# A change to a kernel

A Trainium2 kernel in raw Bass for eight cores. Each change is traced through the code before it is run; then its result is given, and at the end why.

## The inputs

From the reference program:

~~~python
D_MODEL = 1024
BATCH = 8
SEQ = 2048
DEPTH = 2
SG_WIDTH = D_MODEL // 2
SG_CHUNK = 128
SG_GROUPS = 4
CV_WIDTH = D_MODEL // 2
CV_KERNEL = 31
HEAD_DIM = 64
N_Q_HEADS = D_MODEL // 2 // HEAD_DIM
N_KV_HEADS = N_Q_HEADS // 4
Q_WIDTH = N_Q_HEADS * HEAD_DIM
KV_WIDTH = N_KV_HEADS * HEAD_DIM
WINDOW = 128
ROPE_THETA = 10000.0
SC_WIDTH = D_MODEL // 2
SC_KERNEL = 3
N_BRANCH = 4
BRANCH_WIDTH = D_MODEL // 2
D_FF = -(-8 * D_MODEL // (3 * 256)) * 256
EPS = 1e-6
_PROJ_WIDTHS = (2 * SG_WIDTH, 2 * CV_WIDTH, Q_WIDTH, KV_WIDTH, KV_WIDTH, 3 * SC_WIDTH, N_BRANCH * D_MODEL)
PROJ_WIDTH = sum(_PROJ_WIDTHS)
PROJ_SPLITS = tuple(sum(_PROJ_WIDTHS[:i + 1]) for i in range(len(_PROJ_WIDTHS) - 1))
kernel_name = "hybrid_gated_four_mixer_block"
def setup_inputs(seed: int = 0) -> dict:
    key = jax.random.key(seed)
    ks = jax.random.split(key, 24)
    f32 = jnp.float32
    nrm = lambda k, shape, scale: jax.random.normal(k, shape, f32) * scale
    gain = lambda k, shape: 1.0 + 0.02 * jax.random.normal(k, shape, f32)
    return {
        "x": nrm(ks[0], (BATCH, SEQ, D_MODEL), 1.0),
        "norm_mix": gain(ks[1], (DEPTH, D_MODEL)),
        "w_in": nrm(ks[2], (DEPTH, D_MODEL, PROJ_WIDTH), D_MODEL ** -0.5),
        "sg_ln_g": gain(ks[3], (DEPTH, SG_WIDTH)),
        "sg_ln_b": nrm(ks[4], (DEPTH, SG_WIDTH), 0.02),
        "sg_w": nrm(ks[5], (DEPTH, SG_GROUPS, SG_CHUNK, SG_CHUNK), SG_CHUNK ** -0.5),
        "sg_b": 1.0 + nrm(ks[6], (DEPTH, SG_GROUPS, SG_CHUNK), 0.1),
        "cv_w": nrm(ks[7], (DEPTH, CV_KERNEL, CV_WIDTH), CV_KERNEL ** -0.5),
        "cv_b": nrm(ks[8], (DEPTH, CV_WIDTH), 0.02),
        "cv_ln_g": gain(ks[9], (DEPTH, CV_WIDTH)),
        "cv_ln_b": nrm(ks[10], (DEPTH, CV_WIDTH), 0.02),
        "attn_sinks": nrm(ks[11], (DEPTH, N_Q_HEADS), 1.0),
        "sc_w": nrm(ks[12], (DEPTH, SC_KERNEL, SC_WIDTH), SC_KERNEL ** -0.5),
        "w_branch": nrm(ks[13], (DEPTH, N_BRANCH, BRANCH_WIDTH, D_MODEL), BRANCH_WIDTH ** -0.5),
        "w_out": nrm(ks[14], (DEPTH, D_MODEL, D_MODEL), 0.5 * D_MODEL ** -0.5),
        "norm_ffn": gain(ks[15], (DEPTH, D_MODEL)),
        "w_gate_up": nrm(ks[16], (DEPTH, D_MODEL, 2 * D_FF), D_MODEL ** -0.5),
        "w_down": nrm(ks[17], (DEPTH, D_FF, D_MODEL), D_FF ** -0.5),
        "norm_final": gain(ks[18], (D_MODEL,)),
    }
~~~

## The kernel

This version passes the check below. Parts that the changes do not touch are left out, as marked.

~~~python
import contextlib
import itertools
import numpy as np
import concourse.bass as bass
import concourse.mybir as mybir
from concourse.bass_utils import run_bass_kernel_spmd
F32 = mybir.dt.float32
BF16 = mybir.dt.bfloat16
AF = mybir.ActivationFunctionType
ALU = mybir.AluOpType
AX = mybir.AxisListType
_DSZ = {F32: 4, BF16: 2}
D = 1024
S = 2048
NB = 512
HT = 1024
NH = S // HT
DFF = 2816
EPS = 1e-6
PW = 8448
class View:
    __slots__ = ("ap", "regs")
    def __init__(self, ap, regs):
        self.ap = ap
        self.regs = regs
class _Op:
    __slots__ = ("eng", "fn", "waits", "seq", "sig", "dma", "dcnt", "clock")
class Prog:
    ENGS = ("pe", "act", "dve", "pool", "sp")
    def __init__(self, nc):
        self.nc = nc
        self.ops = []
        self.hist = {}
        self.seq = {e: 0 for e in self.ENGS}
        self.last_clock = {e: {} for e in self.ENGS}
        self.dma_cnt = {}
# ... lines 37 to 73 stand in the diff
        op.fn = fn
        op.dma = dma
        op.sig = False
        idx = len(self.ops)
        self.seq[eng] += 1
# ... lines 79 to 85 stand in the diff
                tv = d.dcnt
            else:
                tk = ("eng", d.eng)
                tv = d.seq
                if d.eng == eng:
                    if eng == "pe":
                        continue
                    tv = max(tv, op.seq - 4)
                    while self.ops[self.eng_ops[eng][tv - 1]].dma is not None:
                        tv -= 1
                    if clock.get(tk, 0) >= d.seq:
                        continue
            if clock.get(tk, 0) >= tv:
                continue
            if need.get(tk, 0) < tv:
                need[tk] = tv
            for k, v in d.clock.items():
                if clock.get(k, 0) < v:
                    clock[k] = v
            clock[tk] = max(clock.get(tk, 0), tv)
        op.waits = need
        self.last_clock[eng] = clock
        c2 = dict(clock)
        if dma is not None:
            self.dma_cnt[dma] = self.dma_cnt.get(dma, 0) + 1
            op.dcnt = self.dma_cnt[dma]
        else:
            op.dcnt = 0
            c2[("eng", eng)] = op.seq
        op.clock = c2
        self.ops.append(op)
        self.eng_ops[eng].append(idx)
        self._record(idx, rr, ww)
        return idx
    def emit(self, sems, dma_sems):
        nc = self.nc
        engobj = {"pe": nc.tensor, "act": nc.scalar, "dve": nc.vector, "pool": nc.gpsimd, "sp": nc.sync}
        for op in self.ops:
            for (kind, key), v in op.waits.items():
                if kind == "eng":
                    self.ops[self.eng_ops[key][v - 1]].sig = True
        sigcount = {}
        for e in self.ENGS:
            c = 0
            arr = []
            for oi in self.eng_ops[e]:
                if self.ops[oi].sig:
                    c += 1
                arr.append(c)
            sigcount[e] = arr
        nw = 0
        for op in self.ops:
            eo = engobj[op.eng]
            for (kind, key), v in op.waits.items():
                if kind == "eng":
                    eo.wait_ge(sems[key], sigcount[key][v - 1])
                else:
                    eo.wait_ge(dma_sems[key], 16 * v)
                nw += 1
            ins = op.fn()
            if op.dma is not None:
                ins.then_inc(dma_sems[op.dma], 16)
            elif op.sig:
                ins.then_inc(sems[op.eng], 1)
        return nw
def emit_all(P, nc, final_keys=()):
    with contextlib.ExitStack() as st:
        sems = {e: st.enter_context(nc.semaphore("s_" + e)) for e in P.ENGS}
        dsems = {k: st.enter_context(nc.semaphore("d_" + str(k))) for k in P.dma_cnt}
        nw = P.emit(sems, dsems)
        for k in final_keys:
            nc.sync.wait_ge(dsems[k], 16 * P.dma_cnt[k])
    return nw
def push(h, x):
    h.append(x)
    i = len(h) - 1
    while i and x < h[(i - 1) // 2]:
        h[i] = h[(i - 1) // 2]
        i = (i - 1) // 2
# ... lines 165 to 181 left out
class Pool:
    def __init__(self, key, base, off, slot, n, name, fifo=False, keep=0):
# ... lines 184 to 186 left out
        self.key = key
        self.base = base
        self.off = off
        self.slot = slot
# ... lines 191 to 197 left out
    def older(self, tile):
        while self.tiles[self.first].slot is not None:
            self.first += 1
        c = 0
        for t in itertools.islice(self.tiles, self.first, None):
            if t is tile or c >= self.keep:
                break
            if t.slot is None:
                c += t.nslots
        return min(c, self.keep)
    def find(self, tile):
        k = tile.nslots
        free = self.n - sum(self.busy)
        if free < k or free < k + self.older(tile):
# ... lines 212 to 228 left out
class Tile:
    count = itertools.count()
    def __init__(self, shape, dtype, key=None, base=None, off=None, pool=None):
        self.shape = tuple(shape)
        self.dtype = dtype
        self.esz = _DSZ[dtype]
        st = [1] * len(shape)
        for i in range(len(shape) - 2, -1, -1):
            st[i] = st[i + 1] * shape[i + 1]
        self.strides = st
        self.nbytes = int(np.prod(shape)) * self.esz
        self.pool = pool
        self.slot = None
        self.nslots = 1
        self.key = key
        self.off = off
        self.full = None
        self.users = 0
        if pool is None:
            self.lkey = key
            self.place(base, off)
        else:
            self.lkey = ("t", next(Tile.count))
            self.off = 0
            self.key = pool.key
            self.nslots = -(-self.nbytes // pool.slot)
            pool.tiles.append(self)
            if pool.fifo:
                self.turn = pool.made
                pool.made += 1
    def place(self, base, off):
        self.off = off
        a = base[:, off // 4:(off + self.nbytes + 3) // 4]
        if self.dtype != F32:
            a = a.bitcast(self.dtype)
        if len(self.shape) > 1:
            names = " ".join("d%d" % i for i in range(len(self.shape)))
            kw = {"d%d" % i: int(s) for i, s in enumerate(self.shape)}
            a = a.rearrange("p (%s) -> p %s" % (names, names), **kw)
        self.full = a
    def spans(self, fk):
        rng = []
        for d, k in enumerate(fk):
            if isinstance(k, int):
                rng.append((k, k + 1))
            else:
                lo = 0 if k.start is None else k.start
                hi = self.shape[d] if k.stop is None else k.stop
                assert 0 <= lo < hi <= self.shape[d], (self.shape, fk)
                rng.append((lo, hi))
        t = len(rng) - 1
        while t > 0 and rng[t] == (0, self.shape[t]):
            t -= 1
        out = []
        for idx in itertools.product(*[range(lo, hi) for lo, hi in rng[:t]]):
            b = sum(i * s for i, s in zip(idx, self.strides[:t]))
            out.append(((b + rng[t][0] * self.strides[t]) * self.esz, (b + rng[t][1] * self.strides[t]) * self.esz))
        return out
    def __getitem__(self, key):
        if not isinstance(key, tuple):
            key = (key,)
        fk = tuple(key[1:]) + (slice(None),) * (len(self.shape) - (len(key) - 1))
        return Ref(self, key[0], fk, None)
    def all(self):
        return self[:]
class Ref:
    __slots__ = ("tile", "pk", "fk", "post", "sp")
    def __init__(self, tile, pk, fk, post):
        self.tile = tile
        self.pk = pk
        self.fk = fk
        self.post = post
        self.sp = tile.spans(fk)
    def re(self, fn):
        old = self.post
        return Ref(self.tile, self.pk, self.fk, fn if old is None else (lambda a: fn(old(a))))
    @property
# ... lines 306 to 321 stand in the diff
    __slots__ = ("eng", "parts", "cost", "occ", "prio", "when", "idx", "npred", "succ", "tiles", "table", "load", "dma", "nbytes",
                 "reserve", "start", "end")
class Planner:
    LAT = 0.2
    def __init__(self):
        self.tasks = []
        self.hist = {}
        self.now = 0.0
    def add(self, eng, parts, cost, occ=None, table=None, dma=None, nbytes=0, reserve=0, shift=0.0):
        t = Task()
        t.eng = eng
        t.parts = parts
        t.cost = cost
        t.occ = cost if occ is None else occ
        t.prio = self.now + shift
        t.when = self.now
        t.idx = len(self.tasks)
        t.table = table
        t.load = None
        t.dma = dma
        t.nbytes = nbytes
        t.reserve = reserve
        t.succ = []
        rr = []
        ww = []
        tiles = {}
        for (_, reads, writes) in parts:
# ... lines 349 to 355 stand in the diff
                    tiles[id(r.tile)] = r.tile
# ... lines 357 to 363 stand in the diff
                    tiles[id(r.tile)] = r.tile
# ... lines 365 to 384 stand in the diff
        t.tiles = list(tiles.values())
        for x in t.tiles:
            x.users += 1
        self.tasks.append(t)
        return t
    def run(self, dma_rate, dma_lat, table_cost, table_slack, ahead):
        engs = ("pe", "act", "dve", "pool", "sp")
        ready = {e: [] for e in engs}
        free = {e: 0.0 for e in engs}
        for t in self.tasks:
            if t.npred == 0:
                push(ready[t.eng], (t.prio, t.idx))
        events = []
        now = 0.0
        dma_free = 0.0
        table = [None]
        left = len(self.tasks)
        order = []
        seq = itertools.count()
        done = [False] * len(self.tasks)
        front = [0]
        def can(t):
            while front[0] + 1 < len(done) and (done[front[0]] or self.tasks[front[0]].dma is not None):
                front[0] += 1
            late = t.prio > self.tasks[front[0]].when + ahead
            for x in t.tiles:
                if x.slot is None:
                    if late and not x.pool.fifo:
                        return False
                    if x.pool.fifo and x.pool.given != x.turn:
                        return False
                    if x.pool.find(x) is None:
                        return False
            return True
        def pick(e):
            h = ready[e]
            if not h:
                return None
            popped = []
            best = None
            lim = 40
            while h and lim:
                lim -= 1
                c = pop(h)
                popped.append(c)
                t = self.tasks[c[1]]
                if best is not None and c[0] >= best[0]:
                    break
                if not can(t):
                    continue
                sc = c[0]
                if e == "act" and t.table is not None and table[0] not in t.table:
                    sc += table_slack
                if best is None or sc < best[0]:
                    best = (sc, c)
                if sc == c[0]:
                    break
            for c in popped:
                if best is None or c is not best[1]:
                    push(h, c)
            return None if best is None else self.tasks[best[1][1]]
        while left:
            for e in engs:
                while free[e] <= now + 1e-9:
                    t = pick(e)
                    if t is None:
                        break
                    for x in t.tiles:
                        if x.slot is None:
                            p = x.pool
                            s = p.find(x)
                            assert s is not None
                            x.slot = s
                            for k in range(x.nslots):
                                p.busy[s + k] = True
                            if p.fifo:
                                p.given += 1
                            x.place(p.base, p.off + s * p.slot)
                    extra = 0.0
                    if e == "act" and t.table is not None and table[0] not in t.table:
                        table[0] = t.load = t.table[0]
                        extra = table_cost
# ... lines 467 to 475 stand in the diff
                    push(events, (t.end, next(seq), t))
            nxt = [free[e] for e in engs if free[e] > now + 1e-9 and ready[e]]
            if events:
                nxt.append(events[0][0])
            assert nxt, ("stuck", now, left, [(e, [(self.tasks[i].prio, self.tasks[i].parts[0][0]) for _, i in sorted(ready[e])[:3]]) for e in engs])
            now = max(now, min(nxt))
            while events and events[0][0] <= now + 1e-9:
                _, _, t = pop(events)
                left -= 1
                done[t.idx] = True
                for x in t.tiles:
                    x.users -= 1
                    if x.users == 0:
                        for k in range(x.nslots):
                            x.pool.busy[x.slot + k] = False
                            x.pool.free_at[x.slot + k] = now
                for s in t.succ:
                    s.npred -= 1
                    if s.npred == 0:
                        push(ready[s.eng], (s.prio, s.idx))
        self.span = now
        return order
SM_NMIX, SM_NFFN, SM_SGG, SM_SGB, SM_CVB, SM_CVG, SM_CVLB, SM_SINK, SM_SCW, SM_CVW, SM_N = 0, 8, 16, 20, 24, 28, 32, 36, 44, 56, 180
CP_N = 624
C_ID, C_M01, C_NF, C_ROT, C_HOT, C_BAND, C_N = 0, 128, 256, 264, 392, 456, 648
FIRST = (0, 3, 1)
def _win_perm():
    p = []
    p += list(range(512, 1024))
    p += list(range(0, 512))
    for c in range(4):
        p += list(range(1024 + c * 128, 1024 + (c + 1) * 128))
        p += list(range(1536 + c * 128, 1536 + (c + 1) * 128))
    for j in range(4):
        for hq in (j, 4 + j):
            p += [2048 + hq * 64 + d for d in range(64)]
    p += list(range(2560, 2688))
    p += list(range(2688, 2816))
    for c in range(4):
        p += list(range(3328 + c * 128, 3328 + (c + 1) * 128))
        p += list(range(3840 + c * 128, 3840 + (c + 1) * 128))
        p += list(range(2816 + c * 128, 2816 + (c + 1) * 128))
    for j in range(8):
        for n in FIRST:
            p += list(range(4352 + n * 1024 + j * 128, 4352 + n * 1024 + (j + 1) * 128))
    p += list(range(4352 + 2048, 4352 + 3072))
    assert len(p) == PW
    return np.array(p, dtype=np.int64)
WIN_GROUPS = [512] * 5 + [256] + [384] * 12 + [512] * 2
WIN_OFF = [int(x) for x in np.cumsum([0] + WIN_GROUPS[:-1])]
def _rows(w):
    k, n = w.shape
    return w.reshape(k // 128, 128, n).transpose(1, 0, 2)
def _host_layout(inp, layers):
    f = np.float32
    perm = _win_perm()
    win, wbr, wout, wgu, wdn = [], [], [], [], []
    for l in layers:
        wl = inp["w_in"][l][:, perm]
        slots = []
        for i, (o, g) in enumerate(zip(WIN_OFF, WIN_GROUPS)):
            for part in (range(0, g, 256) if i in (2, 3) else (0,)):
                slots.append(_rows(wl[:, o + part:o + (part + 256 if i in (2, 3) else g)]).reshape(128, -1))
        win.append(np.concatenate(slots, axis=1))
        b = inp["w_branch"][l].transpose(1, 0, 2).reshape(4, 128, 4, 8, 128)
        heads = inp["w_branch"][l][2].reshape(2, 2, 2, 64, 1024).transpose(0, 2, 1, 3, 4).reshape(4, 128, 8, 128)
        b = b.transpose(1, 3, 0, 2, 4)
        wbr.append(np.concatenate([b[:, :, :, FIRST].reshape(128, 8 * 1536), heads.transpose(1, 2, 0, 3).reshape(128, 8 * 512)], axis=1))
        wo = inp["w_out"][l]
        wout.append(np.concatenate([_rows(wo[:, g * 512:(g + 1) * 512]).reshape(128, 4096) for g in range(2)], axis=1))
        gu = []
        for g in range(11):
            cols = []
            for fch in (2 * g, 2 * g + 1):
                cols += list(range(fch * 128, (fch + 1) * 128)) + list(range(DFF + fch * 128, DFF + (fch + 1) * 128))
            gu.append(_rows(inp["w_gate_up"][l][:, cols]).reshape(128, 4096))
        wgu.append(np.concatenate(gu, axis=1))
# ... lines 553 to 614 left out
def build_program(nl=2):
# ... lines 616 to 639 left out
    def fixed(shape, dtype, at=None):
# ... lines 641 to 644 left out
        assert at + n <= SBN, (at, n)
        return Tile(shape, dtype, "sb", sb, at)
    def pool(slot, n, name, fifo=False, keep=0):
        p = Pool("sb", sb, cur[0], slot, n, name, fifo, keep)
        cur[0] += slot * n
        assert cur[0] <= SBN, (name, cur[0])
# ... lines 651 to 656 left out
    rotb = fixed([128], BF16)
# ... lines 658 to 670 left out
    vhat = fixed([8, 512], BF16, xcur.off + 16384)
    uT = fixed([4, HT], BF16, xcur.off + 24576)
# ... lines 673 to 679 left out
    ROPE = [[fixed([HT], F32, o + i * 4096) for i in range(2)] for o in (xcur.off, R1 + 8192)]
    PU = [fixed([2, 2, 192], BF16, mergedT.off + r * 1536) for r in range(4)]
    PT = [fixed([6, 128], BF16, mergedT.off + 6144 + r * 1536) for r in range(4)]
    VP = [fixed([9, 128], BF16, mergedT.off + 12288 + r * 2304) for r in range(2)]
# ... lines 684 to 686 left out
    yCp = fixed([4, HT], BF16, xcur.off + 8192)
# ... lines 688 to 695 left out
    KA = [[fixed([3648], BF16, XN[i].off + r * 7296) for r in range(2)] for i in range(2)]
    xs0 = fixed([8, NB], F32, R1)
    cstage = fixed([C_N], F32, yC.off)
    convp = fixed([CP_N], F32, yC.off + 4096)
# ... lines 700 to 706 left out
    def bank(shape=(512,), dtype=F32):
        return Tile(shape, dtype, pool=p_ps)
    def f32t(shape=(512,)):
        return Tile(shape, F32, pool=p_f)
    def bft(shape=(512,)):
        return Tile(shape, BF16, pool=p_h)
# ... lines 713 to 717 left out
    def mmp(o, l, r, start, stop):
        return ((lambda: nc.tensor.matmul(o.ap, lhsT=l.ap, rhs=r.ap, start=start, stop=stop)), [l, r], [o])
# ... lines 720 to 722 left out
    def pe(parts, cols, reserve=1, shift=0.0):
        c = sum(max(n, 150) * PE_COL + 0.003 for n in cols)
        PL.add("pe", parts, c + 0.2, c, reserve=reserve, shift=shift)
# ... lines 726 to 728 left out
    def act(o, i, func, bias=None, scale=None, accum=None, shift=0.0, marks=()):
# ... lines 730 to 750 left out
        PL.add("act", [(go, rd, wr)], c, c - 0.07, table=TABLE.get(func), shift=shift)
    def acopy(o, i, shift=0.0):
        c = 0.19 + nel(i) / 1200
        PL.add("act", [((lambda: nc.scalar.copy(out=o.ap, in_=i.ap)), [i], [o])], c, c - 0.07, shift=shift)
    def vec(eng, o, n, mk, rd, rate=1.0, shift=0.0, base=0.16):
# ... lines 756 to 759 left out
        PL.add(eng, [(mk, rd, [o])], c, c - 0.05, shift=shift)
    def tt(o, a, b, op, eng="dve", shift=0.0):
        eo = nc.vector if eng == "dve" else nc.gpsimd
        vec(eng, o, nel(a), lambda: eo.tensor_tensor(out=o.ap, in0=a.ap, in1=b.ap, op=op), [a, b], shift=shift)
    def ts(o, i, s1, op0, s2=None, op1=None, eng="dve", rate=1.0, shift=0.0):
# ... lines 765 to 772 left out
        vec(eng, o, nel(i), go, rd, rate, shift=shift)
    def stt(o, a, sc, b, op0, op1, shift=0.0):
        rd = [a, b] + ([sc] if isinstance(sc, Ref) else [])
        vec("dve", o, nel(a), lambda: nc.vector.scalar_tensor_tensor(
            out=o.ap, in0=a.ap, scalar=(sc.ap if isinstance(sc, Ref) else sc), in1=b.ap, op0=op0, op1=op1), rd,
            shift=shift, base=0.2)
    def cp(eng, o, i, shift=0.0):
        eo = nc.vector if eng == "dve" else nc.gpsimd
        vec(eng, o, nel(i), lambda: eo.tensor_copy(out=o.ap, in_=i.ap), [i], 1.0 if isps(i) else 2.0, shift=shift)
# ... lines 782 to 784 left out
    def dma(eng, o_ap, i_ap, rd, wr, key, nbytes, shift=0.0, occ=0.1):
        eo = nc.sync if eng == "sp" else nc.gpsimd
        def go():
            o = o_ap.ap if isinstance(o_ap, Ref) else o_ap
            i = i_ap.ap if isinstance(i_ap, Ref) else i_ap
            return eo.dma_start(out=o, in_=i)
        PL.add(eng, [(go, rd, wr)], 0.1, 0.9 if eng == "pool" else occ, dma=key, nbytes=nbytes, shift=shift)
    def load_w(src, n, after=()):
        t = Tile([n], BF16, pool=p_w)
        dma("pool", t.all(), src, list(after), [t.all()], lambda: "w%d" % t.slot, 128 * n * 4, shift=-60.0)
        return t
    def w3(t, off, kc, w):
        def at(k, lo, hi):
            b = off + k * w
            return t[:, b + lo:b + hi]
# ... lines 800 to 803 left out
    def group(dst, at, c, rhs, nk=8):
        return [mmp(dst, at(k, c * 128, (c + 1) * 128), rhs(k), k == 0, k == nk - 1) for k in range(nk)]
    def stat_rstd(stat, n_inv, rs=None, shift=0.0):
        if rs is None:
            rs = f32t()
        act(rs.all(), stat, AF.Ln, bias=epst.all(), scale=n_inv, shift=shift)
        act(rs.all(), rs.all(), AF.Exp, scale=-0.5, shift=shift)
        return rs
    def setup():
        dma("sp", smalls[0].all(), small_d[0], [], [smalls[0].all()], "small0", 128 * SM_N * 4)
        dma("sp", cstage.all(), consts_d, [], [cstage.all()], "c0", 128 * C_N * 4)
        dma("sp", convp.all(), convp_d, [], [convp.all()], "cp", 128 * CP_N * 4)
        for l in range(1, nl):
            dma("sp", smalls[l].all(), small_d[l], [], [smalls[l].all()], "small%d" % l, 128 * SM_N * 4)
        cp("dve", identb.all(), cstage[:, C_ID:C_ID + 128])
        cp("dve", rotb.all(), cstage[:, C_ROT:C_ROT + 128])
# ... lines 820 to 830 left out
    def layer_setup(l):
# ... lines 832 to 834 left out
        dma("sp", sw.all().re(lambda a: a.rearrange("p g t -> p (g t)")), sgw_d[l], [], [sw.all()], "sgw%d" % l, 128 * 2048)
        dma("sp", sbt.all().re(lambda a: a.rearrange("p g t -> p (g t)")), sgb_d[l], [], [sbt.all()], "sgb%d" % l, 128 * 2048)
        mk = m01b.all().re(lambda a: a.rearrange("p (o t) -> p o t", o=1).to_broadcast([128, 4, 128]))
        tt(wtril.all(), sw.all(), mk, ALU.mult)
        b = bank()
        pe([mmp(b.all(), onesb.all(), wtril.all().re(lambda a: a.rearrange("p g t -> p (g t)")), True, True)], [512])
        for g in range(4):
            stt(T1[:, g, :], b[:, g * 128:(g + 1) * 128], sm[:, SM_SGB + g:SM_SGB + g + 1], sbt[:, g, :], ALU.mult, ALU.add)
    class Adder:
# ... lines 844 to 850 left out
        def mm(self, s, start, stop):
            pe([mmp(self.stat.all(), onesb.all(), s, start, stop)], [self.cols], reserve=0)
        def square(self, x, marks=()):
            s = bft((self.cols,))
# ... lines 855 to 861 left out
            elif i < n - 1:
                a = bft((self.cols,)) if i == n - 2 else (f32t((self.cols,)) if i == 1 else self.acc)
# ... lines 864 to 868 left out
    def norm1_unit(H, b):
# ... lines 870 to 873 left out
        buf = xs0 if H == 0 and b == 1 else xs
        def load():
            step = 2 if H == 0 else 8
            for k in range(0, 8, step):
                src = (x_d if l == 0 else xm_d)[k * 128:(k + step) * 128, t0:t0 + NB].rearrange("(kc p) t -> p kc t", p=128)
                rd = [] if l == 0 else [Mark("xm", (h * 8 + j) * 10, (h * 8 + j) * 10 + 10) for j in range(8)]
                if H == 0 and b == 1:
                    rd = [W0["cf0"][:, 0:2048]]
                dma("sp", buf[:, k:k + step, :], src, rd, [buf[:, k:k + step, :]],
                    "xs%d%d" % (b, k) if H == 0 else "xs", 128 * step * NB * 4, shift=-20.0)
        def go():
            stat = bank()
            add = Adder(stat, 8, NB, "dve" if H else None)
            for k in range(8):
                add.square(buf[:, k, :])
            rs = stat_rstd(stat.all(), 1.0 / D)
            for k in range(8):
                stt(xn[:, k, b * NB:(b + 1) * NB], buf[:, k, :], sm[:, SM_NMIX + k:SM_NMIX + k + 1], rs.all(), ALU.mult, ALU.mult)
        return load, go
    W0 = {}
    def half(H, T):
        l, h = divmod(H, NH)
        first = (h == 0)
        sm = smalls[l]
        xn = XN[H % 2]
        t0 = h * HT
        W = W0 if H == 0 else {}
        def wl(name, src, n, after=()):
            W[name] = load_w(src, n, after)
        def wl_parts(name, src, n, after):
            t = W[name] = Tile([n], BF16, pool=p_w)
            for i in range(2):
                cs = slice(i * n // 2, (i + 1) * n // 2)
                dma("pool", t[:, cs], src[:, cs], list(after), [t[:, cs]], "%s%d" % (name, i), 64 * n * 4, shift=-60.0)
        def win(g):
            o = WIN_OFF[g] * 8
            return win_d[l][:, o:o + 8 * WIN_GROUPS[g]], 8 * WIN_GROUPS[g]
        def xr(b):
            return lambda k: xn[:, k, b * NB:(b + 1) * NB]
        def hist():
            if first:
                return
            put_k(khist[:, 0:128], 0, 2)
            cp("pool", V[:, 0, :], V[:, 8, :])
            for r in range(2):
                rows = slice(r * 64, r * 64 + 64)
                cp("dve", VP[r][rows, 0, :], V[rows, 0, :])
        ka = KA[(H + 1) % 2]
        def fills_k():
            for r in range(2):
                o = ka[r].all().re(lambda a: a.rearrange("p (b t) -> p b t", b=19))
                i = bandb.all().re(lambda a: a.rearrange("p (b t) -> p b t", b=1).to_broadcast([128, 19, 192]))
                vec("dve", o, 3648, lambda o=o, i=i: nc.vector.tensor_copy(out=o.ap, in_=i.ap), [i], 2.0)
        def fills():
            for r in range(2):
                o = qa[r].all().re(lambda a: a.rearrange("p a b g t -> p (a b g) t"))
                i = hotb.all().re(lambda a: a.rearrange("p (b t) -> p b t", b=1).to_broadcast([128, 64, 64]))
                vec("dve", o, 4096, lambda o=o, i=i: nc.vector.tensor_copy(out=o.ap, in_=i.ap), [i], 2.0)
        def fill_values():
            for t in VP:
                mset(t.all(), 0.0, "pool")
        def put_k(src, b0, nb):
            for r in range(2):
                rows = slice(r * 64, r * 64 + 64)
                o = ka[r][rows, b0 * 192:(b0 + nb) * 192].re(lambda a: a.rearrange("p (b r t) -> p b r t", r=3, t=64))
                i = Ref(src.tile, rows, src.fk, lambda a: a.rearrange("p (b r t) -> p b r t", r=1, t=64).to_broadcast([64, nb, 3, 64]))
                vec("dve", o, nb * 192, lambda o=o, i=i: nc.vector.tensor_copy(out=o.ap, in_=i.ap), [i], 2.0)
        cosT, sinT = ROPE[1 if H else 0]
        def ropes():
            dep = [] if H else [W0["cf1"].all()]
            dma("sp", cosT.all(), rope_d[0][:, t0:t0 + HT], dep, [cosT.all()], "cos", 128 * HT * 4, shift=-10.0)
            dma("sp", sinT.all(), rope_d[1][:, t0:t0 + HT], dep, [sinT.all()], "sin", 128 * HT * 4, shift=-10.0)
        def rope(at, c, b, dst):
            cs = slice(b * NB, (b + 1) * NB)
            q = bank()
# ... lines 949 to 956 stand in the diff
            tt(c2.all(), r.all(), sinT[:, cs], ALU.mult)
            tt(dst, a.all(), c2.all(), ALU.add, eng="pool")
        def q_unit(j, b):
            qt = bft()
            rope(w3(W["q"], 0, 8, 512), j, b, qt.all())
            for k in range(2):
                rows = slice(k * 64, k * 64 + 64)
                o, i = qa[k][rows, j // 2, b * 8:(b + 1) * 8, j % 2, :], qt[rows].re(lambda a: a.rearrange("p (b t) -> p b t", t=64))
                if H == 0 and k:
                    acopy(o, i)
                else:
                    cp("dve", o, i)
        def k_unit(b):
            kt = bft()
            rope(w3(W["kv"], 0, 8, 256), 0, b, kt.all())
            put_k(kt[:, 0:512], 2 + b * 8, 8)
            if b == 1:
                cp("dve", khist.all(), kt[:, 384:512])
        def v_unit(b):
            at = w3(W["kv"], 0, 8, 256)
            p = bank((4, 128))
            parts = []
            for ti in range(4):
                o = b * NB + ti * 128
                parts += [mmp(p[:, ti, :], xn[:, k, o:o + 128], at(k, 128, 256), k == 0, k == 7) for k in range(8)]
            pe(parts, [128] * 32)
            acopy(V[:, 1 + b * 4:5 + b * 4, :], p.all())
            for r in range(2):
                rows = slice(r * 64, r * 64 + 64)
                acopy(VP[r][rows, 1 + b * 4:5 + b * 4, :], p[rows, :, :])
        att = {}
        def att_a(t):
            n, hh = divmod(t, 2)
            lone = first and n == 0
            nks = (64, 128) if lone else (192, 192)
            los = (128, 64) if lone else (0, 0)
            A = lambda lo, hi: ast[:, t % 6, lo:hi]
            scs = []
            for e in range(2):
                i, nk = n * 2 + e, nks[e]
                nr = nk // 64
                sc = bank((2, nk))
                scs.append(sc)
                k0 = i * 192 + (3 - nr) * 256
                kv = ka[hh][:, k0:k0 + nr * 256].re(lambda a, nr=nr: a.rearrange("p (r c) -> p r c", r=nr)[:, :, 0:64])
                pe([mmp(sc[:, p, :], qa[hh][:, p, i, :, :].re(lambda a: a.rearrange("p g t -> p (g t)")), kv, True, True) for p in range(2)],
                   [nk] * 2, reserve=1)
                vec("dve", A(2 * e, 2 * e + 2), 2 * nk, lambda e=e, sc=sc: nc.vector.tensor_reduce(
                    out=A(2 * e, 2 * e + 2).ap, in_=sc.all().ap, axis=AX.X, op=ALU.max), [sc.all()])
            stt(A(4, 8), A(0, 4), -0.125, nsinks[l][:, hh * 4:hh * 4 + 4], ALU.mult, ALU.min)
            tt(A(12, 16), A(4, 8), sm[:, SM_SINK + hh * 4:SM_SINK + hh * 4 + 4], ALU.add)
            pu = PU[t % 4]
            for e in range(2):
                for p in range(2):
                    g = e * 2 + p
                    act(pu[:, p, e, los[e]:los[e] + nks[e]], scs[e][:, p, :], AF.Exp, bias=A(4 + g, 5 + g), scale=0.125, accum=A(8 + g, 9 + g))
            act(A(16, 20), A(12, 16), AF.Exp)
            tt(A(20, 24), A(8, 12), A(16, 20), ALU.add)
            vec("dve", A(24, 28), 32, lambda: nc.vector.reciprocal(out=A(24, 28).ap, in_=A(20, 24).ap), [A(20, 24)])
            for g in range(4):
                x = pu[:, g % 2, g // 2, los[g // 2]:los[g // 2] + nks[g // 2]]
                ts(x, x, A(24 + g, 25 + g), ALU.mult, rate=4.0)
            att[t] = (n, hh, lone)
        def att_b(t):
            n, hh, lone = att[t]
            pu = PU[t % 4]
            p = bank((6, 128), BF16)
            todo = [(pr, s) for s in range(1 if lone else 0, 3) for pr in range(2)]
            def src(pr, s):
                return pu[:, pr, :, :].re(lambda a, s=s: a.rearrange("p e t -> p (e t)")[:, s * 128:s * 128 + 128])
            if lone:
                for pr in range(2):
                    mset(pu[:, pr, 1, 0:64], 0.0)
            pe([trp(p[:, 2 * s + pr, :], src(pr, s)) for pr, s in todo], [128] * len(todo), reserve=0)
            pt = PT[t % 4]
            s0 = 2 if lone else 0
            acopy(pt[:, s0:6, :], p[:, s0:6, :])
        def att_c(t):
# ... lines 1035 to 1037 left out
            o = bank((2, 2, 64))
            parts = []
            for e in range(2):
# ... lines 1041 to 1044 left out
                for i, (v, s) in enumerate(terms):
                    for pr in range(2):
                        rows = slice(pr * 64, pr * 64 + 64)
                        parts.append(mmp(o[rows, e, :, :].re(lambda a: a.rearrange("p g t -> p (g t)")),
                                         v, pt[:, 2 * s + pr, :], i == 0, i == len(terms) - 1))
            pe(parts, [128] * len(parts), reserve=0)
            y = yAt[:, hh * 2:hh * 2 + 2, n * 128:(n + 1) * 128].re(lambda a: a.rearrange("p g (e t) -> p e g t", e=2))
            acopy(y, o.all())
        def gv_unit(ti):
            at = w3(W["gv"], 0, 8, 512)
            p = bank()
            pe([mmp(p.all(), xn[:, k, ti * 128:(ti + 1) * 128], at(k, 0, 512), k == 0, k == 7) for k in range(8)], [512] * 8)
            vg = f32t()
            act(vg.all(), p.all(), AF.Gelu)
            g = lambda lo, hi: gst[:, ti, lo:hi]
# ... lines 1060 to 1065 left out
        def u_unit(c, b):
            p = bank()
            pe(group(p.all(), w3(W["u"], 0, 8, 512), c, xr(b)), [512] * 8)
            act(uT[:, c, b * NB:(b + 1) * NB], p.all(), AF.Gelu)
        def mix_unit(g, b):
            p = bank((4, 128))
            pe([mmp(p[:, i, :], vhat[:, b * 4 + i, g * 128:(g + 1) * 128], wtril[:, g, :], True, True) for i in range(4)], [128] * 4)
# ... lines 1073 to 1076 left out
        def sc_unit(c, b):
            at = w3(W["sc%d" % c], 0, 8, 384)
            pcg, ph, pbg = bank(), bank(), bank()
# ... lines 1080 to 1104 left out
        def glu_unit(c, b):
            at = w3(W["cf%d" % (c // 2)], c % 2 * 2048, 8, 256)
            pa, pg = bank(), bank()
# ... lines 1108 to 1117 left out
            if b == 1:
                dma("sp", cin_d[c].rearrange("a p m -> p a m"), YP[:, c, :, :], [YP[:, c, :, :]], [Mark("ci", c, c + 1)], "ci%d" % c, 128 * 2112, occ=0.6)
                for p in range(4):
                    dma("sp", YS[32 * p:32 * p + 32, c * 4:c * 4 + 4, :], cin_d[c, p].rearrange("(g t) m -> t g m", g=4), [Mark("ci", c, c + 1)],
                        [Mark("ys", c * 4 + p, c * 4 + p + 1)], "ys%d" % c, 32 * 2112, occ=0.6)
# ... lines 1123 to 1139 left out
        def conv_pe(c):
            for h2 in range(2):
                p = bank((2, 256))
                parts = []
                for i in range(2):
                    n = c * 4 + h2 * 2 + i
                    for dd in range(9):
                        fn, rd, wr = mmp(p[:, i, :], MD[c % 2][:, (h2 * 2 + i) * 9 + dd, :], YS[:, n, dd:dd + 256], dd == 0, dd == 8)
# ... lines 1148 to 1153 left out
            dma("sp", cout_d[c].rearrange("g p m -> p g m"), OS[c % 2].all(), [OS[c % 2].all()], [Mark("co", c, c + 1)], "co%d" % c, 128 * 2048, occ=0.6)
            for g in range(4):
                o = yCp[32 * g:32 * g + 32, c, :].re(lambda a: a.rearrange("t (q m) -> t q m", q=4))
                dma("sp", o, cout_d[c, g].rearrange("(q t) m -> t q m", q=4), [Mark("co", c, c + 1)], [Mark("yc", c * 16 + g * 4, c * 16 + g * 4 + 4)], "yc%d" % c,
                    32 * 2048, occ=0.6)
# ... lines 1159 to 1166 left out
        def cln_unit(b):
            cs = slice(b * NB, (b + 1) * NB)
            src = yC if H else yCp
            b1, b2 = bank(), bank()
            parts = [mmp(b1.all(), onesb.all(), src[:, c, cs], c == 0, c == 3) for c in range(4)]
# ... lines 1172 to 1192 left out
        def merge_one(wg, go_, gw, c, wb, bo, bw, y, cs, b):
            pg, pb = bank(), bank()
            pe(group(pg.all(), w3(wg, go_, 8, gw), c, xr(b)), [512] * 8)
            pe([mmp(pb.all(), wb[:, bo + kc * bw:bo + kc * bw + 128], y[:, kc, cs], kc == 0, kc == 3) for kc in range(4)], [512] * 4)
# ... lines 1197 to 1216 left out
        def load_x(j, c0, n):
            src = (x_d if l == 0 else xm_d)[j * 128:(j + 1) * 128, t0 + c0:t0 + c0 + n]
            rd = [] if l == 0 else [Mark("xm", (h * 8 + j) * 10, (h * 8 + j) * 10 + 10)]
            dma("sp", xcur[:, j, c0:c0 + n], src, rd, [xcur[:, j, c0:c0 + n]], "xc%d%d" % (j, c0), 128 * n * 4)
        n2 = {}
        adds = {}
        def square_acc(key, j, c0, n):
            if j == 0:
                n2[(key, c0)] = bank((n,))
                adds[(key, c0)] = Adder(n2[(key, c0)], 8, n, "dve" if key == "f" or H == 3 else "pool")
            adds[(key, c0)].square(xcur[:, j, c0:c0 + n])
        def wout_unit(j, b):
            p = bank()
# ... lines 1230 to 1233 left out
        def norm2_unit(b):
            cs = slice(b * NB, (b + 1) * NB)
            rs = stat_rstd(n2[("f", b * NB)].all(), 1.0 / D, shift=-16.0)
            for k in range(8):
                stt(xn[:, k, cs], xcur[:, k, cs], sm[:, SM_NFFN + k:SM_NFFN + k + 1], rs.all(), ALU.mult, ALU.mult)
        def up_unit(f, b):
            at = w3(W["gu%d" % (f // 2)], 0, 8, 512)
            pg, pu_ = bank(), bank()
# ... lines 1242 to 1246 left out
        def down_unit(j, c0, n):
            p = bank((n,))
            cs = slice(c0, c0 + n)
            w = W["d%d" % j]
            pe([mmp(p.all(), w[:, f * 128:(f + 1) * 128], gT[:, f, cs], f == 0, f == 21) for f in range(22)], [n] * 22)
# ... lines 1252 to 1255 left out
            elif c0:
                mk = Mark("xm", (h * 8 + j) * 10, (h * 8 + j) * 10 + 10)
                dma("sp", xm_d[j * 128:(j + 1) * 128, t0:t0 + HT], xcur[:, j, :], [xcur[:, j, :]], [mk], "xst%d" % j, 128 * HT * 4)
        last = H + 1 == nhalf
        def final_unit(c0, n, js=range(8)):
            cs = slice(c0, c0 + n)
            if ("rs", c0) not in n2:
                n2[("rs", c0)] = stat_rstd(n2[("y", c0)].all(), 1.0 / D, f32t((n,)), shift=-16.0 if last else 0.0)
            rs = n2[("rs", c0)]
            for j in js:
                stt(xcur[:, j, cs], xcur[:, j, cs], nfin[:, j:j + 1], rs.all(), ALU.mult, ALU.mult)
                if (j - js[0]) % 4 == 3 or j == js[-1]:
                    j0 = j - (j - js[0]) % 4
                    o = y_d[j0 * 128:(j + 1) * 128, t0 + c0:t0 + c0 + n].rearrange("(j p) t -> p j t", p=128)
                    dma("sp", o, xcur[:, j0:j + 1, cs], [xcur[:, j0:j + 1, cs]], [], "y%d%d" % (j0, c0), 128 * n * 4 * (j + 1 - j0))
# ... lines 1271 to 1273 left out
        def put_w(name, g, after=()):
# ... lines 1275 to 1307 left out
        put(0, hist)
# ... lines 1309 to 1344 left out
        assert abs(at_ - T["merge"]) < 3, (H, at_ - T["merge"])
# ... lines 1346 to 1448 left out
    units.sort(key=lambda u: (u[0], u[1]))
# ... lines 1450 to 1455 left out
    for t in order:
        key = t.dma() if callable(t.dma) else t.dma
        if t.load is not None:
            P.add("act", (lambda t=t: nc.scalar.preload_act_table_set(t.load)))
        for fn, reads, writes in t.parts:
            P.add(t.eng, fn, reads, writes, key)
# ... lines 1462 to 1481 left out
~~~

## The check

Each version is built for the chip and then run in the instruction-level simulator with its race detector on. The run must end, and the outputs must be finite and agree with the reference within bounds. A version can fail by a data race, a semaphore race, a deadlock, NaN or inf, wrong values, a read of memory that it has not written, or a refusal by the build. The simulator fills memory that was never written with NaN and refuses most reads of bytes that still belong to an earlier tile.

## Change 1, to the kernel above

~~~diff
--- before.py
+++ after.py
@@ -37,37 +37,37 @@
         self.eng_ops = {e: [] for e in self.ENGS}
     def _deps(self, reads, writes):
         deps = []
-        for (key, lo, hi) in reads:
+        for (key, lo, hi, p0, p1) in reads:
             for r in self.hist.get(key, ()):
-                if r[3] and r[0] < hi and lo < r[1]:
+                if r[3] and r[0] < hi and lo < r[1] and r[4] < p1 and p0 < r[5]:
                     deps.append(r[2])
-        for (key, lo, hi) in writes:
+        for (key, lo, hi, p0, p1) in writes:
             for r in self.hist.get(key, ()):
-                if r[0] < hi and lo < r[1]:
+                if r[0] < hi and lo < r[1] and r[4] < p1 and p0 < r[5]:
                     deps.append(r[2])
         return deps
     def _record(self, idx, reads, writes):
-        for (key, lo, hi) in reads:
-            self.hist.setdefault(key, []).append([lo, hi, idx, False])
-        for (key, lo, hi) in writes:
+        for (key, lo, hi, p0, p1) in reads:
+            self.hist.setdefault(key, []).append([lo, hi, idx, False, p0, p1])
+        for (key, lo, hi, p0, p1) in writes:
             h = self.hist.setdefault(key, [])
-            h[:] = [r for r in h if not (lo <= r[0] and r[1] <= hi)]
-            h.append([lo, hi, idx, True])
+            h[:] = [r for r in h if not (lo <= r[0] and r[1] <= hi and p0 <= r[4] and r[5] <= p1)]
+            h.append([lo, hi, idx, True, p0, p1])
     def add(self, eng, fn, reads=(), writes=(), dma=None):
         rr = []
         ww = []
         for v in reads:
-            for (k, lo, hi) in v.regs:
+            for (k, lo, hi, p0, p1) in v.regs:
                 if k == "ps":
-                    ww.append((k, lo // 2048 * 2048, -(-hi // 2048) * 2048))
+                    ww.append((k, lo // 2048 * 2048, -(-hi // 2048) * 2048, 0, 128))
                 else:
-                    rr.append((k, lo, hi))
+                    rr.append((k, lo, hi, p0, p1))
         for v in writes:
-            for (k, lo, hi) in v.regs:
+            for (k, lo, hi, p0, p1) in v.regs:
                 if k == "ps":
-                    ww.append((k, lo // 2048 * 2048, -(-hi // 2048) * 2048))
+                    ww.append((k, lo // 2048 * 2048, -(-hi // 2048) * 2048, 0, 128))
                 else:
-                    ww.append((k, lo, hi))
+                    ww.append((k, lo, hi, p0, p1))
         ww = list(dict.fromkeys(ww))
         op = _Op()
         op.eng = eng
@@ -79,7 +79,7 @@
         op.seq = self.seq[eng]
         clock = dict(self.last_clock[eng])
         need = {}
-        for di in sorted(set(self._deps(rr, ww))):
+        for di in sorted(set(self._deps(rr, ww)), reverse=True):
             d = self.ops[di]
             if d.dma is not None:
                 tk = ("dma", d.dma)
@@ -306,16 +306,19 @@
     def ap(self):
         a = self.tile.full[(self.pk,) + self.fk]
         return a if self.post is None else self.post(a)
+    def rows(self):
+        k = self.pk
+        return (0 if k.start is None else k.start), (128 if k.stop is None else k.stop)
     def lregs(self):
         o = 0 if self.tile.pool is not None else self.tile.off
-        return [(self.tile.lkey, o + lo, o + hi) for lo, hi in self.sp]
+        return [(self.tile.lkey, o + lo, o + hi) + self.rows() for lo, hi in self.sp]
     @property
     def regs(self):
-        return [(self.tile.key, self.tile.off + lo, self.tile.off + hi) for lo, hi in self.sp]
+        return [(self.tile.key, self.tile.off + lo, self.tile.off + hi) + self.rows() for lo, hi in self.sp]
 class Mark:
     __slots__ = ("regs",)
     def __init__(self, key, lo, hi):
-        self.regs = [(key, lo, hi)]
+        self.regs = [(key, lo, hi, 0, 128)]
     def lregs(self):
         return self.regs
 class Task:
@@ -349,7 +352,7 @@
             for r in reads:
                 for g in r.lregs():
                     if isinstance(r, Ref) and r.tile.key == "ps":
-                        ww.append((g[0], -1, 1 << 30))
+                        ww.append((g[0], -1, 1 << 30, 0, 128))
                     else:
                         rr.append(g)
                 if isinstance(r, Ref) and r.tile.pool is not None:
@@ -357,7 +360,7 @@
             for r in writes:
                 for g in r.lregs():
                     if isinstance(r, Ref) and r.tile.key == "ps":
-                        ww.append((g[0], -1, 1 << 30))
+                        ww.append((g[0], -1, 1 << 30, 0, 128))
                     else:
                         ww.append(g)
                 if isinstance(r, Ref) and r.tile.pool is not None:
@@ -365,20 +368,20 @@
         rr = list(dict.fromkeys(rr))
         ww = list(dict.fromkeys(ww))
         preds = set()
-        for (key, lo, hi) in rr:
+        for (key, lo, hi, p0, p1) in rr:
             for h in self.hist.get(key, ()):
-                if h[3] and h[0] < hi and lo < h[1]:
+                if h[3] and h[0] < hi and lo < h[1] and h[4] < p1 and p0 < h[5]:
                     preds.add(h[2])
-        for (key, lo, hi) in ww:
+        for (key, lo, hi, p0, p1) in ww:
             for h in self.hist.get(key, ()):
-                if h[0] < hi and lo < h[1]:
+                if h[0] < hi and lo < h[1] and h[4] < p1 and p0 < h[5]:
                     preds.add(h[2])
-        for (key, lo, hi) in rr:
-            self.hist.setdefault(key, []).append((lo, hi, t.idx, False))
-        for (key, lo, hi) in ww:
+        for (key, lo, hi, p0, p1) in rr:
+            self.hist.setdefault(key, []).append((lo, hi, t.idx, False, p0, p1))
+        for (key, lo, hi, p0, p1) in ww:
             h = self.hist.setdefault(key, [])
-            h[:] = [r for r in h if not (lo <= r[0] and r[1] <= hi)]
-            h.append((lo, hi, t.idx, True))
+            h[:] = [r for r in h if not (lo <= r[0] and r[1] <= hi and p0 <= r[4] and r[5] <= p1)]
+            h.append((lo, hi, t.idx, True, p0, p1))
         t.npred = len(preds)
         for p in preds:
             self.tasks[p].succ.append(t)
@@ -467,9 +470,12 @@
                     t.start = now
                     free[e] = now + extra + t.occ
                     if t.dma is not None:
-                        b = max(free[e], dma_free)
-                        dma_free = b + t.nbytes / dma_rate
-                        t.end = dma_free + dma_lat
+                        if t.nbytes < 50000:
+                            t.end = free[e] + 2 * dma_lat
+                        else:
+                            b = max(free[e], dma_free)
+                            dma_free = b + t.nbytes / dma_rate
+                            t.end = dma_free + dma_lat
                     else:
                         t.end = now + extra + t.cost + self.LAT
                     order.append(t)
@@ -949,8 +955,10 @@
             pe(group(q.all(), at, c, xr(b)), [512] * 8, reserve=2)
             qb = bft()
             acopy(qb.all(), q.all())
-            r = bank()
-            pe([mmp(r.all(), rotb.all(), qb.all(), True, True)], [512], reserve=0, shift=-4.0)
+            r = bft()
+            for i in range(4):
+                o, s = r[32 * i:32 * i + 32], qb[32 * (i ^ 1):32 * (i ^ 1) + 32]
+                dma("sp", o, s, [s], [o], lambda: "ro%d" % r.slot, 32 * 1024, shift=-4.0, occ=0.6)
             a = f32t()
             c2 = f32t()
             tt(a.all(), q.all(), cosT[:, cs], ALU.mult)
~~~

### Trace

1. The hunks, in order.
- `Prog._deps`, `_record`, `add`: regions gain a partition range `p0, p1`; PSUM regions are forced to whole banks and `0, 128`.
- `Prog.add`: dependencies are walked newest first (`reverse=True`).
- `Ref.rows`, `lregs`, `regs`, `Mark`: supply the range from `pk`; marks get `0, 128`.
- `Planner.add` (three hunks): the same range in the planner's history.
- `Planner.run`: DMAs under 50000 bytes get a shorter modelled end time.
- `rope`: PSUM tile `r` and the `rotb` matmul go; `r` becomes a `bft()` tile of `p_h`, filled by four SP DMAs from `qb`, all on key `"ro%d" % r.slot`.

2. `rows()`. Every printed index has a slice as first key (`:`, `rows`, `32 * p:32 * p + 32`), so `k.start` exists. A `Ref(src.tile, rows, ...)` in `put_k` reads and writes the same 64 rows it declares. `acopy(VP[r][rows, ...], p[rows, :, :])` is a PSUM read and is widened to `0, 128` by `ww.append((k, lo // 2048 * 2048, ..., 0, 128))`, so bank exclusion between engines survives.

3. Does row tracking drop a needed edge? A partial write now erases only history it covers in bytes and rows: `p0 <= r[4] and r[5] <= p1`. A write to rows 0:64 of `ka[0]` after `fills_k` leaves the full-row record in place, so `att_a`, reading all rows, depends on both. Disjoint partitions are disjoint SBUF bytes, so the removed edges guarded nothing. YS and yCp traffic goes through marks, unchanged.

4. Does `reverse=True` lose a wait? A dependency is skipped when `clock.get(tk, 0) >= tv`, where the clock came from a newer op already waited on. For a compute op, `c2[("eng", eng)] = op.seq` and `clock` holds what it waited for. For a DMA, `op.clock` is its issuing engine's clock without its own engine entry, valid once the DMA has landed. Either order yields implied waits; this closes, provided each DMA wait value means "landed". That proviso is tested in step 6.

5. The new DMAs, i = 0 to 3: `r[0:32] <- qb[32:64]`, `r[32:64] <- qb[0:32]`, `r[64:96] <- qb[96:128]`, `r[96:128] <- qb[64:96]`. Each is 32 partitions × 512 bf16 = 32768 bytes, bf16 to bf16, SBUF to SBUF on `nc.sync`: no cast, legal. `qb` is written whole by `acopy(qb.all(), q.all())`; each DMA reads `[s]` and depends on it. All 128 rows of `r` are written before `tt(c2.all(), r.all(), sinT[:, cs], ALU.mult)`, whose two SBUF inputs both start at partition 0. The lambda reads `r.slot` at emit time, and `r` is local to each `rope` call, so the key is right.

6. Semaphore `d_ro<s>`. With row tracking the four DMAs write disjoint rows, so none waits on another; they are in flight together on one semaphore, counts 16, 32, 48, 64 on first use. Who waits, and for what value?
- The reader `tt(c2...)` depends on all four: `tv = d.dcnt` is 4 for the newest, wait `16 * 4 = 64`. Only the full total meets it.
- The next owner of `qb`'s slot: `qb` is released when `users == 0`, after all four tasks. A full write overlaps all four read records, so it needs the largest `dcnt`, again the total, or skips it if already known.
- A partial-row writer of a reused slot is the danger. The new `r` DMAs are exactly such writers: if a later `r` lands in a slot that earlier held a `qb`, DMA i=0 writes rows 0:32, which overlap only the read by the earlier DMA i=1 (source `qb[0:32]`). Its dependency is that DMA alone, plus the ACT write.

7. Follow that case with numbers. Earlier call: `qb` in slot A, `r` in slot B, key `roB`, counts 1 to 4 if the planner issues them in `idx` order (equal `prio`, tie by `idx`). Later call: `r` in slot A, not fully overwritten between. Its i=0 DMA on SP depends on old DMA i=1, `dcnt = 2`, so `need[("dma","roB")] = 2` and SP executes `wait_ge(d_roB, 32)` unless SP's clock already has `roB >= 2`. SP's clock learns that only through a wait on something that knew it: the new DMA also depends on its own `qb` copy on ACT, walked first by `reverse=True`. Whether that ACT op's clock contains `roB = 4` depends on whether ACT earlier waited on a DVE or Pool op after the old `tt(c2...)`. The new `acopy` reads PSUM written by PE and writes a reused slot; it may or may not carry that knowledge.

8. Is a wait for 32 ambiguous? The Trainium skill, DMA: Bandwidth & Descriptors, states that with two DMAs in flight on one semaphore a wait can pass before the intended DMA has landed, because the other's engine completions fill the count, and that completion is not FIFO per issuing engine. With four unordered increments, 32 can be met by a mix of engine completions of all four while i=1 still reads `qb[0:32]`. Then i=1's partial wait for old i=0 is `dcnt = 1`, covered by 2; i=2 needs old i=3, `dcnt = 4`; so the first wait is the partial one.

9. How likely is the slot pattern? `rope` runs 10 times per half (8 `q_unit`, 2 `k_unit`), 40 in all, each taking `qb`, `r` and `qt`/`kt` from `p_h`. `qb` is freed right after its four DMAs, so reuse of a `qb` slot by an `r` is close to certain at least once; ACT's clock is unlikely to cover the old `tt(c2...)` then. The slot choice in `Pool.find` is in left-out lines.

10. A second reuse: `r` again in slot B. The new DMAs depend on the DVE read of the old `r`, which knew count 4, so increments 5 to 8 come after 64; ordered.

11. Values. The DMAs swap 32-row halves without a sign; `rotb` came from `C_ROT`. Whether the sign of rotate-half sat in `rotb` or in `rope_d[1]` is in left-out host lines, which the diff does not alter.

12. Planner timing only shifts the schedule; `Prog` rebuilds waits from real addresses. One PSUM bank fewer, one `p_h` tile more per call; new semaphores number at most the `p_h` slots, and the existing count is not printed.

13. Weighing. The row tracking and reversed walk are sound by themselves. The printed lines allow a wait at an intermediate value of `d_ro<s>` among four unordered DMAs when an `r` reuses a `qb` slot, and 40 calls make that very probable. It would be met during the run, before any value comparison; a sign fault cannot be shown from printed lines. The forecast is a semaphore race.

Verdict before the run: it fails with a semaphore race (chance of passing: 27 in 100).

### Result

The version failed with a semaphore race.

~~~text
SemaphoreRace: SP (I-1092) waits for semaphore $142 d_ro5 >= 32, which can be met by SP (I-939) (incremented it to 16), SP (I-948) (incremented it to 32) and also by SP (I-953) (incremented it to 48), SP (I-958) (incremented it to 64): on hardware the wait may pass after either.
~~~

## Trying a fix

Steps 6 to 8 found it: `d_ro5` is the `d_roB` of step 7, I-1092 its later row write, I-939, I-948, I-953 and I-958 the four swap DMAs. Declaring `qb.all()` as each one's source makes every reuser wait for 64, without more semaphores than per-DMA keys would need.

~~~diff
--- before.py
+++ after.py
@@ -959,5 +959,5 @@
             for i in range(4):
                 o, s = r[32 * i:32 * i + 32], qb[32 * (i ^ 1):32 * (i ^ 1) + 32]
-                dma("sp", o, s, [s], [o], lambda: "ro%d" % r.slot, 32 * 1024, shift=-4.0, occ=0.6)
+                dma("sp", o, s, [qb.all()], [o], lambda: "ro%d" % r.slot, 32 * 1024, shift=-4.0, occ=0.6)
             a = f32t()
             c2 = f32t()
~~~

Any row write into a former `qb` slot now overlaps all four read records and waits for the group's total. A former `r` slot is guarded by the DVE read, whose clock holds that total. The four writes stay disjoint, so they still overlap in time, and the semaphore count is unchanged. The remaining risk is a hidden second fault: the sign of the rotation, if `rotb` carried it, or another order the row ranges dropped. Chance of passing: 72 in 100.

The patched version passed the check.

The run confirms that full-`qb` read records remove the partial wait; the patched version was not run on a chip, and that a reused `qb` slot caused the wait stays likely, as `Pool.find` is left out. It cures the fault. It gives up an early start of a row write on one finished swap. "makes every reuser wait for 64" is too broad: the total grows by 64 per use, and an access whose clock holds it emits no wait.

## Why change 1 failed

The deciding rule is in the Trainium skill, DMA: Bandwidth & Descriptors: with several DMAs in flight on one semaphore, a partial count does not show which has landed. `tv = d.dcnt` also stands in the passing kernel. There a new writer overlapped every reader of the same byte range whatever its rows, and the grouped `ys` and `yc` DMAs use marks, which span all rows before and after the change. On a chip the wait can pass while the swap it was meant for still reads its `qb` rows. Within one ring a later write does come after an earlier read, but nothing is ordered across engines, so the new DMA could overwrite those rows unless both DMAs put the same rows on the same rings, which no printed line shows.

The trace in hindsight. Step 7 decided it, with its wait for 32 on SP; step 8 supplied the rule. Step 3 is false where it says that the removed edges "guarded nothing": this holds for bytes, but whole-row records would have made a later writer of the slot overlap all four reads, which keeps its wait at the total. The patch restores that for the reads of `qb` alone. Step 1's "shorter modelled end time" is not shown: the new end skips the queue, but `2 * dma_lat` can exceed `t.nbytes / dma_rate + dma_lat` on an idle queue, and neither constant is printed. Step 5's lambda runs at `key = t.dma()`, where ops are added to `P`, not at emit; the slot is the same. Recounted: 32 × 512 × 2 = 32768 bytes; 10 calls in each of 4 halves make 40. Steps 7 and 9 rested on the left-out `Pool.find` and on a guess about ACT's clock; the message shows that the wait was emitted, and the pairing with a reused `qb` slot stays likely. The sign doubt of step 11 and the semaphore count of step 12 rested on left-out lines; the patched version keeps the same transfers and keys and agrees with the reference, so neither is a fault under this check.

To carry over. When a change puts several unordered DMAs on one semaphore, or narrows dependency tracking over such a group, list every later access, slot reuse included, that overlaps only some of those DMAs, and check that it waits for the whole group's total or that an earlier wait already covers that total. Ordering the DMAs, or giving each its own semaphore, also removes the partial wait.
